# A change to a kernel

A Trainium2 kernel in raw Bass. Each change is traced through the code before it is run; then its result is given, and at the end why.

## The inputs

From the reference program:

~~~python
D_MODEL = 1024
BATCH = 1
SEQ = 256
DEPTH = 2
CHUNK = 64
N_A_LAYERS = DEPTH // 2
N_B_LAYERS = DEPTH - N_A_LAYERS
A_HEADS = 8
A_HEAD_DIM = D_MODEL // A_HEADS
B_HEADS = 16
B_HEAD_DIM = D_MODEL // B_HEADS
LEFT_CHUNKS = 8
BAND = (LEFT_CHUNKS + 1) * CHUNK
REL_MIN = -(CHUNK - 1)
REL_MAX = 256
N_REL = REL_MAX - REL_MIN + 1
ATTN_SCALE = B_HEAD_DIM ** -0.5
N_GROUPS = 4
EXPERTS_PER_GROUP = 8
N_EXPERTS = N_GROUPS * EXPERTS_PER_GROUP
TOP_K = 2
D_EXPERT = 512
MOE_BLOCK = 256
D_PLE = 256
EPS = 1e-6
NEG_INF = -1e30
kernel_name = "yoco_hgrn2_chunkattn_hiermoe"
_drawn_inputs = setup_inputs
def setup_inputs(seed: int = 0) -> dict:
    key = jax.random.key(seed)
    ks = jax.random.split(key, 24)
    f32 = jnp.float32
    D, F, E, G = D_MODEL, D_EXPERT, N_EXPERTS, N_GROUPS
    def nrm(k, shape, scale):
        return jax.random.normal(k, shape, f32) * scale
    def gain(k, shape):
        return 1.0 + 0.05 * jax.random.normal(k, shape, f32)
    return {
        "x": nrm(ks[0], (BATCH, SEQ, D), 1.0),
        "p": nrm(ks[1], (DEPTH, BATCH, SEQ, D_PLE), 1.0),
        "a_w_in": nrm(ks[2], (N_A_LAYERS, D, 4 * D), D ** -0.5),
        "a_lb_logits": nrm(ks[3], (N_A_LAYERS + 1, D), 0.1),
        "a_out_norm": gain(ks[4], (N_A_LAYERS, D)),
        "a_w_o": nrm(ks[5], (N_A_LAYERS, D, D), D ** -0.5),
        "kv_norm": gain(ks[6], (D,)),
        "w_kv": nrm(ks[7], (D, 2 * D), D ** -0.5),
        "b_w_q": nrm(ks[8], (N_B_LAYERS, D, D), D ** -0.5),
        "b_rel_bias": nrm(ks[9], (N_B_LAYERS, B_HEADS, N_REL), 0.5),
        "b_w_o": nrm(ks[10], (N_B_LAYERS, D, D), D ** -0.5),
        "norm_mix": gain(ks[11], (DEPTH, D)),
        "norm_ffn": gain(ks[12], (DEPTH, D)),
        "norm_ple": gain(ks[13], (DEPTH, D)),
        "moe_w_group": nrm(ks[14], (DEPTH, D, G), D ** -0.5),
        "moe_b_group": nrm(ks[15], (DEPTH, G), 0.01),
        "moe_w_expert": nrm(ks[16], (DEPTH, D, E), D ** -0.5),
        "moe_b_expert": nrm(ks[17], (DEPTH, E), 0.01),
        "moe_w_gate": nrm(ks[18], (DEPTH, E, D, F), D ** -0.5),
        "moe_w_up": nrm(ks[19], (DEPTH, E, D, F), D ** -0.5),
        "moe_w_down": nrm(ks[20], (DEPTH, E, F, D), F ** -0.5),
        "ple_w_proj": nrm(ks[21], (DEPTH, D_PLE, D), D_PLE ** -0.5),
        "ple_w_gate": nrm(ks[22], (DEPTH, D, D), D ** -0.5),
        "final_norm": gain(ks[23], (D,)),
    }
def setup_inputs(seed=0):
    import zlib
    import numpy as np
    out = dict(_drawn_inputs(seed))
    spreads = {}
    factors = {'kv_norm': 3.638, 'norm_ple': 3.227, 'moe_b_group': 8.0, 'moe_b_expert': 5.076}
    for name, (base, spread) in spreads.items():
        noise = np.random.default_rng([zlib.crc32(name.encode()), seed]).standard_normal(out[name].shape)
        drawn = base * np.exp(spread * noise) if base else spread * noise
        out[name] = __import__('jax').numpy.asarray(drawn.astype(out[name].dtype))
    for name, factor in factors.items():
        out[name] = (out[name] * factor).astype(out[name].dtype)
    return out
~~~

## The kernel

This version passes the check below. Parts that the changes do not touch are left out, as marked.

~~~python
from contextlib import ExitStack
import concourse.bass as bass
from concourse import mybir
F32 = mybir.dt.float32
F32R = mybir.dt.float32r
I32 = mybir.dt.int32
ALU = mybir.AluOpType
ACT = mybir.ActivationFunctionType
AX = mybir.AxisListType.X
P = 128
D = 1024
SEQ = 256
NT = SEQ // P
NC = D // P
CHUNK = 64
BANK = 512
A_HEADS = 8
HALF_A = A_HEADS // 2
B_HEADS = 16
B_DIM = D // B_HEADS
HALF_B = B_HEADS // 2
ATTN_SCALE = B_DIM ** -0.5
N_REL = 320
D_PLE = 256
GROUPS = 4
PER_GROUP = 8
EXPERTS = GROUPS * PER_GROUP
D_EXPERT = 512
ROUTES = GROUPS + EXPERTS
EPS = 1e-6
MASKED = -1e30
SLOTS = 32
BATCH_E = P // SLOTS
COLS = P // SLOTS
RING = 8
SLOT = NC * BANK
BODY_E = 8
# ... lines 38 to 47 stand in the diff
        self.eng, self.sem, self.base, self.n = eng, sem, base, 0
    def link(self, ins):
        self.n += 1
        ins.then_inc(self.sem, 1)
        self.eng.wait_ge(self.sem, self.base + self.n)
# ... lines 53 to 57 left out
def build(nc, x, p, a_w_in, a_lb_logits, a_out_norm, a_w_o, kv_norm, w_kv, b_w_q, b_rel_bias,
# ... lines 59 to 61 left out
    with ctx:
        def sb(name, shape, dt=F32):
            return ctx.enter_context(nc.sbuf_tensor(name, shape, dt))
        def sem(name):
            return ctx.enter_context(nc.semaphore(name))
        def sems(name):
            return [sem(f"{name}{layer}") for layer in range(2)]
        ring = sb("ring", [P, RING, SLOT])
        xs = sb("xs", [P, NT, D])
# ... lines 71 to 78 stand in the diff
        ones = sb("ones", [P, P])
        causal = sb("causal", [P, P])
# ... lines 81 to 84 left out
        w_route = sb("w_route", [P, 2, NC, ROUTES])
        b_route = sb("b_route", [P, 2, ROUTES])
        gains = sb("gains", [P, 7, NC])
# ... lines 88 to 92 left out
        root = sb("root", [P, NT])
        rstd = sb("rstd", [P, NT])
# ... lines 95 to 98 left out
        def view(at, n):
            return work[:, at:at + n]
# ... lines 101 to 113 left out
        routeT = xs_flat.rearrange("p (c s) -> p c s", c=NC)
# ... lines 115 to 121 left out
        y_sb = view(2176, 1024)
        rank = view(3200, 64).rearrange("p (t e) -> p t e", t=NT)
# ... lines 124 to 129 stand in the diff
        g_max, g_sum, g_w, top1, top2, top_d, top_x, top_s, w_1, w_2 = (
# ... lines 131 to 137 left out
        p_tok = view(4096, 512).rearrange("p (t m) -> p t m", t=NT)
        pT = view(4608, 512).rearrange("p (k s) -> p k s", k=NT)
        sig = view(5120, 1024).rearrange("p (t n) -> p t n", t=NT)
# ... lines 141 to 153 left out
        acc = ctx.enter_context(nc.psum_tensor("acc", [P, NT, D], F32))
        pb = ctx.enter_context(nc.psum_tensor("pb", [P, 4, BANK], F32))
        x_in, small_in, route_in, late_in = sem("x_in"), sem("small_in"), sem("route_in"), sem("late_in")
        p_in = sem("p_in")
        landed = [sem(f"landed{s}") for s in range(RING)]
# ... lines 159 to 165 stand in the diff
        dve_step = sem("dve_step")
# ... lines 167 to 172 stand in the diff
            sem(n) for n in ("exp_done", "kinv_ready", "ktail_ready", "qdec_ready", "v_ready", "og_ready"))
        kt_ps, kt_ready, at_ps, at_ready, kv_ps, st_ready = (
            sem(n) for n in ("kt_ps", "kt_ready", "at_ps", "at_ready", "kv_ps", "st_ready"))
        o_ps, osq_done, oms_ready, oroot_ready, o_ready = (
            sem(n) for n in ("o_ps", "osq_done", "oms_ready", "oroot_ready", "o_ready"))
        ot_ps, ot_ready, added = sem("ot_ps"), sem("ot_ready"), sem("added")
        pt_ps, pt_ready = sem("pt_ps"), sem("pt_ready")
# ... lines 180 to 182 left out
            sems(n) for n in ("pick_ready", "pgt_ps", "pgt_ready", "xg_ps", "xg_ready", "h_ps"))
# ... lines 184 to 191 stand in the diff
        fin_ready = sem("fin_ready")
        def over_d(w):
            return w.rearrange("(p c) n -> p c n", c=NC)
        def over_rows(w):
            return w.rearrange("(c p) n -> p c n", p=P)
# ... lines 197 to 219 stand in the diff
            if src is None:
                return ring[:, s]
            return ring[:, s, 0:src.shape[1] * src.shape[2]].rearrange("p (c n) -> p c n", n=src.shape[2])
        QKV = ((0, 0), (1, 0), (0, 1), (0, 2), (1, 1), (1, 2))
        QKV_BANKS = (0, 2, 0, 2, 0, 0)
        def arrived(eng, key):
            s, value = place[key]
# ... lines 227 to 264 stand in the diff
            return ap.unsqueeze(len(ap.shape)).to_broadcast(list(ap.shape) + [n])
        block = ctx.enter_context(nc.Block())
        @block.sync
        def _(sp):
            def load(key, src):
                sp.dma_start(slot_of(key, src), src).then_inc(landed[place[key][0]], 16)
            def load_expert(layer, i, k):
                e = k // 3
                s = k % RING
                kind = expert_slots(e % BODY_E).index(s)
                if kind < 2:
                    w = (moe_w_gate, moe_w_up)[kind]
                    src = w[layer][i * BODY_E + e].rearrange("(p c) n -> p (c n)", c=NC)
                    dst = ring[:, s, :]
                else:
                    src = moe_w_down[layer][i * BODY_E + e].rearrange("(c p) n -> p c n", p=P)
                    dst = ring[:, s, :].rearrange("p (c n) -> p c n", c=4)
                sp.dma_start(dst, src).then_inc(moe_landed[layer][s], 16)
            def experts(layer, phase, blocks):
                rounds = sp.alloc_register(f"sp_rounds{layer}")
# ... lines 285 to 298 stand in the diff
                            sp.wait_ge(moe_freed[layer], it * BODY_E + (k // 3 + 2))
                            load_expert(layer, i, k + RING)
# ... lines 301 to 333 left out
        def _(pool):
# ... lines 335 to 354 left out
            for la in range(2):
# ... lines 356 to 367 stand in the diff
                act.dma_start(w_route[:, la, :, 0:GROUPS], over_d(moe_w_group[la])).then_inc(route_in, 16)
                act.dma_start(w_route[:, la, :, GROUPS:], over_d(moe_w_expert[la])).then_inc(route_in, 16)
# ... lines 370 to 378 stand in the diff
            norm(0, xs)
            act.wait_ge(lb_ready, 1)
            act.activation(lb[:, 2:4, :], lb[:, 2:4, :], ACT.Exp).then_inc(lbe, 1)
            def gates_f(h):
                for b in range(2):
                    act.wait_ge(pj_ps, 8 * h + b + 1)
                    act.activation(t_key[:, BANK * b:BANK * b + BANK], pb[:, b, :], ACT.Sigmoid).then_inc(sig_done, 1)
# ... lines 386 to 404 stand in the diff
                        act.wait_ge(o_ready, t + 1)
                    act.activation(og_tok[:, t], bank3((3, 0)[t], P), ACT.Silu).then_inc(og_ready, 1)
# ... lines 407 to 414 left out
            def out_squares(h):
                act.wait_ge(ktail_ready, 2)
                for t in range(NT):
                    act.wait_ge(o_ps, 2 * h + t + 1)
                    act.activation(o_sq[:, BANK * t:BANK * t + BANK], pb[:, (3, 0)[t], :],
# ... lines 420 to 455 stand in the diff
                    with act.Fori(0, BODIES) as i:
                        it = r * BODIES + i
                        for b in range(BATCHES):
                            act.wait_ge(pgt_ps[layer], it * BATCHES + (b + 1))
                            act.activation(pick_gT, pb[:, 3, 256:512], ACT.Copy).then_inc(pgt_ready[layer], 1)
                            for e in range(BATCH_E * b, BATCH_E * b + BATCH_E):
# ... lines 462 to 465 left out
                                at = SLOTS * (e % BATCH_E)
                                act.wait_ge(y_ps[layer], it * BODY_E + (e + 1))
                                for g, done in ((0, moe_freed), (1, y_act)):
# ... lines 469 to 477 stand in the diff
                                  ap=[[1, CHUNK], [N_REL, B_HEADS], [1, SEQ]])).then_inc(late_in, 16)
                    act.dma_start(bias[0:CHUNK, :, CHUNK:], bass.AP(tensor=rel.tensor, offset=rel.offset,
                                  ap=[[1, CHUNK], [N_REL, B_HEADS], [1, SEQ - CHUNK]])).then_inc(late_in, 16)
                else:
# ... lines 482 to 502 stand in the diff
                h, kind = QKV[n]
                first = QKV_BANKS[n]
# ... lines 505 to 510 left out
            def exps(n):
# ... lines 512 to 514 left out
                for t, (a, b) in ((1, (0, 256)), (0, (256, 384))):
# ... lines 516 to 547 stand in the diff
            def split(bank, hi, lo, gain=None):
                if gain is None:
                    step.link(dve.tensor_copy(hi, bank))
                    return dve.tensor_tensor(lo, bank, hi.bitcast(F32), ALU.subtract)
                step.link(dve.tensor_tensor(hi, bank, wide(gain, P), ALU.mult))
                for c in range(4):
# ... lines 554 to 571 stand in the diff
            step.link(dve.tensor_tensor(lb[:, 2:4], cols[:, 0:2 * A_HEADS].rearrange("p (r h) -> p r h", r=2),
                                        lb[:, 0].unsqueeze(1).to_broadcast([P, 2, A_HEADS]), ALU.subtract))
# ... lines 574 to 663 left out
            def first_hot(hot, dif, eq, cum):
                step.link(dve.tensor_scalar(eq, dif, 0.0, None, ALU.is_equal))
                m = eq.shape[2]
                for t in range(NT):
                    last = dve.tensor_tensor_scan(cum[:, t], ones[:, 0:m], eq[:, t], 0.0, ALU.mult, ALU.add)
                    step.link(last)
# ... lines 670 to 681 stand in the diff
# ... lines 682 to 724 left out
                with dve.Fori(0, rounds) as r:
# ... lines 726 to 756 left out
# ... lines 757 to 772 stand in the diff
            norm(3, xs)
            transposed(3, G_MIX1)
            dve.wait_ge(qkv_ps, 4)
# ... lines 776 to 816 left out
        def _(pe):
            def inject():
                for t in range(NT):
                    for j in range(2):
                        half = slice(BANK * j, BANK * j + BANK)
                        pe.matmul(acc[:, t, half], ident[:], xs[:, t, half], start=True, stop=True)
            def transposes(stage, n, turn=None, after=None):
                for j in range(2):
                    for t in range(NT):
                        pe.wait_ge(hn_ready, 2 * n + t + 1)
                        if after:
                            after(t, j)
                        for c in range(4):
# ... lines 830 to 832 left out
                            else:
# ... lines 834 to 887 stand in the diff
            pe.wait_ge(const_ready, 1)
            pe.wait_ge(small_in, 16 * 6)
            pe.transpose(pb[:, 3, 0:3 * A_HEADS], rows[:], ident[0:3 * A_HEADS, 0:3 * A_HEADS]).then_inc(cols_ps, 1)
# ... lines 891 to 894 left out
                def free(b):
                    if h == 0:
                        pe.wait_ge(ht_ready, 4)
                    else:
                        pe.wait_ge(kt_ready, 3)
# ... lines 900 to 902 left out
                def free(b):
                    if h and b == 0:
                        pe.wait_ge(sig_done, 4)
                    elif h:
                        pe.wait_ge(st_ready, 1)
# ... lines 908 to 911 left out
                def free(t):
                    if h == 0 and t == 0:
                        pe.wait_ge(sig_done, 2)
                    pe.wait_ge(qdec_ready, 2 * h + 1 + (t if h else 0))
# ... lines 916 to 918 left out
                def free(t):
                    if h == 0:
                        pe.wait_ge(qdec_ready, 2)
                    else:
                        pe.wait_ge(o_ready, t + 1)
# ... lines 924 to 984 left out
                def ready(t):
                    pe.wait_ge(o_ready, 2 * h + t + 1)
                    pe.wait_ge(v_ready, 3 + t)
# ... lines 988 to 1006 left out
# ... lines 1007 to 1028 stand in the diff
                pe.matmul(ranks[:, 0:EXPERTS], before[:], chosen[:, 0], start=True, stop=True)
                pe.matmul(ranks[:, EXPERTS:2 * EXPERTS], ones[:], chosen[:, 0], start=True, stop=False)
                pe.matmul(ranks[:, EXPERTS:2 * EXPERTS], before[:], chosen[:, 1], start=False, stop=True)
# ... lines 1032 to 1037 stand in the diff
                    with pe.Fori(0, BODIES) as i:
# ... lines 1039 to 1042 left out
            def experts(layer, it, b):
# ... lines 1044 to 1091 left out
                for t in range(NT):
                    for j in range(2):
                        last = pe.matmul(acc[:, t, BANK * j:BANK * j + BANK], pick_gT[:, P * t:P * t + P],
                                         y_sb[:, BANK * j:BANK * j + BANK], start=False, stop=True,
# ... lines 1096 to 1120 stand in the diff
            inject()
            transposes(3, 3)
# ... lines 1123 to 1129 stand in the diff
            def q_k(n):
# ... lines 1131 to 1168 left out
                def ready(t):
                    pe.wait_ge(oa_ready, 2 * h + 2)
# ... lines 1171 to 1180 left out
            heads(0)
# ... lines 1182 to 1192 stand in the diff
        'b_w_o', 'norm_mix', 'norm_ffn', 'norm_ple', 'moe_w_group', 'moe_b_group', 'moe_w_expert',
# ... lines 1194 to 1213 left out
~~~

## The check

Each version is built for the chip and then run in the instruction-level simulator with its race detector on. The run must end, and the outputs must be finite and agree with the reference within bounds. A version can fail by a data race, a semaphore race, a deadlock, NaN or inf, wrong values, a read of memory that it has not written, or a refusal by the build. The simulator fills memory that was never written with NaN and refuses most reads of bytes that still belong to an earlier tile. The race detector takes semaphore waits and drains, with what follows from them, as order. Queue order serves between TensorE's matmuls and transposes, except in the row-tile case below; on another engine it does not order a compute instruction's write after an earlier compute instruction's read, whatever the distance. It also counts as data races, when nothing orders them, two engines on one PSUM bank and 32-partition quadrant, reads included; two matmuls from different row tiles of one tiling mode into one bank and quadrant; and two Pool instructions in which different Q7 cores both read or both write the same 16 partitions, the cores being counted from each operand's start partition. A wait on an engine's compute instruction covers its earlier compute instructions. Most reads of SBUF or PSUM bytes last written under another tensor's name are refused, padding included.

## Change 1, to the kernel above

~~~diff
--- before.py
+++ after.py
@@ -38,10 +38,13 @@
 BODY_BLOCKS = 3 * BODY_E
 BODIES = EXPERTS // BODY_E
 BATCHES = BODY_E // BATCH_E
-BLOCKS_A, BLOCKS_B, BLOCKS_C = 10, 11, 3
+BLOCKS_A, BLOCKS_B, BLOCKS_C = 11, 11, 2
+PROJ = 10
 DENSE_RING = RING - 1
-QUARTERS = 4
-QUARTER = SLOT // QUARTERS
+PIECE = BANK
+PIECES = SLOT // PIECE
+SPLIT_BUFS = 4
+FIRST, REST = range(PIECES // 2), range(PIECES // 2, PIECES)
 (G_MIX0, G_MIX1, G_FFN0, G_FFN1, G_PLE0, G_PLE1, G_KV) = range(7)
 class Count:
     def __init__(self, eng, sem, base=0):
@@ -71,8 +74,8 @@
         hn = sb("hn", [P, NT, NC, P])
         hT_hi = sb("hT_hi", [P, NC, SEQ], F32R)
         hT_lo = sb("hT_lo", [P, NC, SEQ], F32R)
-        w_hi = sb("w_hi", [P, 2, QUARTER], F32R)
-        w_lo = sb("w_lo", [P, 2, QUARTER], F32R)
+        w_hi = sb("w_hi", [P, SPLIT_BUFS, PIECE], F32R)
+        w_lo = sb("w_lo", [P, SPLIT_BUFS, PIECE], F32R)
         ident = sb("ident", [P, P])
         flip = sb("flip", [P, P])
         before = sb("before", [P, P])
@@ -124,6 +127,7 @@
         gate = view(3264, 64).rearrange("p (t e) -> p t e", t=NT)
         rank8 = view(3328, 16).rearrange("p (t e) -> p t e", t=NT)
         gate8 = view(3344, 16).rearrange("p (t e) -> p t e", t=NT)
+        dump = view(0, 2048).rearrange("p (t d) -> p t d", t=NT)
         def pair(at, m):
             return view(at, NT * m).rearrange("p (t m) -> p t m", t=NT)
         logit = pair(3360, ROUTES)
@@ -159,7 +163,7 @@
         moe_landed = [[sem(f"moe_landed{la}_{s}") for s in range(RING)] for la in range(2)]
         moe_freed = sems("moe_freed")
         out_done = sem("out_done")
-        hi_ready, lo_ready, quarter_used = sem("hi_ready"), sem("lo_ready"), sem("quarter_used")
+        hi_ready, lo_ready, piece_used = sem("hi_ready"), sem("lo_ready"), sem("piece_used")
         pool_step, const_ready, zeroed, bias_mask = (
             sem("pool_step"), sem("const_ready"), sem("zeroed"), sem("bias_mask"))
         cols_ps, lb_ready, lbe = sem("cols_ps"), sem("lb_ready"), sem("lbe")
@@ -167,6 +171,7 @@
         sq_done, ms_ready, root_ready, hn_ready = (
             sem("sq_done"), sem("ms_ready"), sem("root_ready"), sem("hn_ready"))
         tr_ps, ht_ready = sem("tr_ps"), sem("ht_ready")
+        rstd_ready, normed, wroute_ready = sem("rstd_ready"), sem("normed"), sem("wroute_ready")
         pj_ps, sig_done, f_ready, ln_done, cum_ready, tail_ready = (
             sem(n) for n in ("pj_ps", "sig_done", "f_ready", "ln_done", "cum_ready", "tail_ready"))
         exp_done, kinv_ready, ktail_ready, qdec_ready, v_ready, og_ready = (
@@ -184,8 +189,8 @@
         silu_done, hid_ready, hidT_ps, hidT_ready, y_ps, y_act, y_dve, scat_done, dve_loop = (
             sems(n) for n in ("silu_done", "hid_ready", "hidT_ps", "hidT_ready", "y_ps", "y_act",
                               "y_dve", "scat_done", "dve_loop"))
-        gate_ps, proj_ps, sig_ready, xs_ready = (
-            sem(n) for n in ("gate_ps", "proj_ps", "sig_ready", "xs_ready"))
+        gate_ps, proj_ps, pp_ready, sig_ready, xs_ready = (
+            sem(n) for n in ("gate_ps", "proj_ps", "pp_ready", "sig_ready", "xs_ready"))
         qkv_ps, qkv_ready, s_ps, s_ready, e_ready, pT_ps, pT_ready, oa_ps, oa_ready = (
             sem(n) for n in ("qkv_ps", "qkv_ready", "s_ps", "s_ready", "e_ready", "pT_ps",
                              "pT_ready", "oa_ps", "oa_ready"))
@@ -197,23 +202,24 @@
         blocks_a = [over_d(a_w_in[0][:, s * D + h * 512:s * D + h * 512 + 512])
                     for h in range(2) for s in (1, 0, 2, 3)]
         blocks_a += [over_rows(a_w_o[0][512 * j:512 * j + 512, :]) for j in range(2)]
-        def embedding(layer):
-            gates = [over_d(ple_w_gate[layer][:, 512 * j:512 * j + 512]) for j in range(2)]
-            return gates + [over_rows(ple_w_proj[layer])]
-        blocks_b = embedding(0)
+        def gate_blocks(layer):
+            return [over_d(ple_w_gate[layer][:, 512 * j:512 * j + 512]) for j in range(2)]
+        blocks_a += [over_rows(ple_w_proj[0])]
+        blocks_b = gate_blocks(0)
         blocks_b += [over_d(b_w_q[0][:, 512 * h:512 * h + 512]) for h in range(2)]
         for h in range(2):
             blocks_b += [over_d(w_kv[:, a + 512 * h:a + 512 * h + 512]) for a in (0, D)]
         blocks_b += [over_rows(b_w_o[0][512 * j:512 * j + 512, :]) for j in range(2)]
-        blocks_c = embedding(1)
+        blocks_b += [over_rows(ple_w_proj[1])]
+        blocks_c = gate_blocks(1)
         assert (len(blocks_a), len(blocks_b), len(blocks_c)) == (BLOCKS_A, BLOCKS_B, BLOCKS_C)
         place, uses, dense = {}, [0] * RING, []
         for phase, blocks in (("a", blocks_a), ("b", blocks_b), ("c", blocks_c)):
             for j in range(len(blocks)):
-                s = (j - len(blocks)) % DENSE_RING
+                s = j % DENSE_RING
                 uses[s] += 1
                 place[phase, j] = s, 16 * uses[s]
-                if phase == "a" or j != 2:
+                if j != PROJ:
                     dense.append((phase, j))
         def slot_of(key, src=None):
             s = place[key][0]
@@ -227,38 +233,37 @@
             eng.wait_ge(landed[s], value)
         def wait_used(eng, phase, j):
             if (phase, j) in dense:
-                eng.wait_ge(lo_ready, QUARTERS * (dense.index((phase, j)) + 1))
+                eng.wait_ge(lo_ready, PIECES * (dense.index((phase, j)) + 1))
             else:
-                eng.wait_ge(proj_ps, 4)
+                eng.wait_ge(proj_ps, 4 if phase == "a" else 8)
         def wait_product(eng, phase, j):
-            last_two = dict(a=BLOCKS_A, b=BLOCKS_B, c=BLOCKS_C + 2)[phase] - 2
-            if j >= last_two:
-                eng.wait_ge(added, (3 if phase == "b" else 1) + j - last_two)
+            if phase != "c" and j >= 8:
+                eng.wait_ge(added, (3 if phase == "b" else 1) + j - 8)
             elif phase == "a":
                 eng.wait_ge(pj_ps, 2 * j + 2)
             elif j < 2:
                 eng.wait_ge(gate_ps, (4 if phase == "c" else 0) + 2 * j + 2)
             else:
-                eng.wait_ge(qkv_ps, 2 * (j - 3) + 2)
-        def high(act, key, quarters):
+                eng.wait_ge(qkv_ps, 2 * (j - 2) + 2)
+        def high(act, key, pieces):
             n = dense.index(key)
             arrived(act, key)
-            for u in quarters:
-                k = QUARTERS * n + u
-                m, v = divmod(k - 2, QUARTERS)
-                if m >= 0 and v < QUARTERS - 1:
-                    act.wait_ge(quarter_used, (QUARTERS - 1) * m + v + 1)
+            for u in pieces:
+                k = PIECES * n + u
+                m, v = divmod(k - SPLIT_BUFS, PIECES)
+                if m >= 0 and v < PIECES - 1:
+                    act.wait_ge(piece_used, (PIECES - 1) * m + v + 1)
                 elif m >= 0:
                     wait_product(act, *dense[m])
-                act.activation(w_hi[:, k % 2], ring[:, place[key][0], QUARTER * u:QUARTER * u + QUARTER],
+                act.activation(w_hi[:, k % SPLIT_BUFS], ring[:, place[key][0], PIECE * u:PIECE * u + PIECE],
                                ACT.Copy).then_inc(hi_ready, 1)
         def low(pool, key):
             n = dense.index(key)
-            for u in range(QUARTERS):
-                k = QUARTERS * n + u
+            for u in range(PIECES):
+                k = PIECES * n + u
                 pool.wait_ge(hi_ready, k + 1)
-                pool.tensor_tensor(w_lo[:, k % 2], ring[:, place[key][0], QUARTER * u:QUARTER * u + QUARTER],
-                                   w_hi[:, k % 2].bitcast(F32), ALU.subtract).then_inc(lo_ready, 1)
+                pool.tensor_tensor(w_lo[:, k % SPLIT_BUFS], ring[:, place[key][0], PIECE * u:PIECE * u + PIECE],
+                                   w_hi[:, k % SPLIT_BUFS].bitcast(F32), ALU.subtract).then_inc(lo_ready, 1)
         def bank3(b, m):
             return pb[:, b, :].rearrange("p (a n) -> p a n", n=m)
         def wide(ap, n):
@@ -285,14 +290,14 @@
                 sp.reg_mov(rounds, 1)
                 with sp.Fori(0, rounds) as r:
                     sp.wait_ge(moe_freed[layer], r * EXPERTS + 1)
-                    for k in range(RING):
-                        if k < DENSE_RING:
-                            wait_used(sp, phase, len(blocks) - DENSE_RING + k)
-                        elif layer == 0:
-                            sp.wait_ge(o_ps, 4)
-                        else:
-                            sp.wait_ge(s_ps, B_HEADS)
-                        load_expert(layer, 0, k)
+                    for j in range(len(blocks) - DENSE_RING, len(blocks)):
+                        wait_used(sp, phase, j)
+                        load_expert(layer, 0, place[phase, j][0])
+                    if layer == 0:
+                        sp.wait_ge(o_ps, 4)
+                    else:
+                        sp.wait_ge(s_ps, B_HEADS)
+                    load_expert(layer, 0, DENSE_RING)
                     with sp.Fori(0, BODIES - 1) as i:
                         it = r * BODIES + i
                         for k in range(BODY_BLOCKS):
@@ -356,12 +361,26 @@
                 pool.memset(more_i[:, la:la + 1], 0).then_inc(moe_freed[la], 1)
             pool.memset(view(1024, 1536), 0.0).then_inc(zeroed, 1)
             pool.memset(view(3584, 1024), 0.0).then_inc(zeroed, 1)
-            for j in range(BLOCKS_A):
-                low(pool, ("a", j))
+            for key in dense[:BLOCKS_A - 1]:
+                low(pool, key)
+            pool.wait_ge(small_in, 16 * 6)
+            pool.wait_ge(route_in, 16 * 8)
+            for la, gain in enumerate((G_FFN0, G_FFN1)):
+                pool.tensor_tensor(w_route[:, la], w_route[:, la], wide(gains[:, gain], ROUTES),
+                                   ALU.mult).then_inc(wroute_ready, 1)
+            def normalise(layer):
+                pool.wait_ge(tr_ps, 4 * (1 + 4 * layer) + 4)
+                pool.wait_ge(rstd_ready, 2 + 3 * layer)
+                for t in range(NT):
+                    pool.tensor_scalar(hn[:, t], hn[:, t], rstd[:, t:t + 1], None, ALU.mult).then_inc(normed, 1)
+            normalise(0)
             pool.wait_ge(hn_ready, 6)
             pool.memset(bias[0:CHUNK, :, 0:CHUNK], MASKED).then_inc(bias_mask, 1)
-            for phase, j in dense[BLOCKS_A:]:
-                low(pool, (phase, j))
+            for key in dense[BLOCKS_A - 1:BLOCKS_A + BLOCKS_B - 2]:
+                low(pool, key)
+            normalise(1)
+            for key in dense[BLOCKS_A + BLOCKS_B - 2:]:
+                low(pool, key)
         @block.scalar
         def _(act):
             for la in range(2):
@@ -370,9 +389,15 @@
                 act.dma_start(b_route[:, la, 0:GROUPS], moe_b_group[la].partition_broadcast(P)).then_inc(route_in, 16)
                 act.dma_start(b_route[:, la, GROUPS:], moe_b_expert[la].partition_broadcast(P)).then_inc(route_in, 16)
             def norm(n, src):
-                for t in range(NT):
-                    act.activation(hn[:, t].rearrange("p c q -> p (c q)"), src[:, t], ACT.Square,
+                squares(src, hn[:].rearrange("p t c q -> p t (c q)"))
+                roots(n)
+            def squares(src, dump, ready=None):
+                for t in range(NT):
+                    if ready:
+                        ready(t)
+                    act.activation(dump[:, t], src[:, t], ACT.Square,
                                    accum_out=ssq[:, t:t + 1]).then_inc(sq_done, 1)
+            def roots(n):
                 act.wait_ge(ms_ready, n + 1)
                 act.activation(root[:], ms[:], ACT.Sqrt).then_inc(root_ready, 1)
             act.wait_ge(x_in, 16)
@@ -386,19 +411,19 @@
             def decay_exps(h):
                 act.wait_ge(f_ready, h + 1)
                 act.activation(t_log, t_key, ACT.Ln).then_inc(ln_done, 1)
-                high(act, ("a", 4 * h + 1), (2, 3))
+                high(act, ("a", 4 * h + 1), REST)
                 act.wait_ge(cum_ready, h + 1)
                 act.activation(t_exp, t_cum, ACT.Exp).then_inc(exp_done, 1)
                 act.activation(k_inv, t_cum, ACT.Exp, scale=-1.0).then_inc(exp_done, 1)
                 act.wait_ge(tail_ready, h + 1)
                 act.activation(t_log, t_log, ACT.Exp).then_inc(exp_done, 1)
             def values(h):
-                high(act, ("a", 4 * h + 3), (0, 1))
+                high(act, ("a", 4 * h + 3), FIRST)
                 for t in range(NT):
                     act.wait_ge(pj_ps, 8 * h + 5 + t)
                     act.activation(v_tok[:, t], pb[:, 1 + t, :], ACT.Copy).then_inc(v_ready, 1)
-                high(act, ("a", 4 * h + 3), (2, 3))
-                high(act, ("a", 4 * h + 4), (0, 1))
+                high(act, ("a", 4 * h + 3), REST)
+                high(act, ("a", 4 * h + 4), FIRST)
                 for t in range(NT):
                     act.wait_ge(pj_ps, 8 * h + 7 + t)
                     if h:
@@ -420,36 +445,47 @@
                                    ACT.Square).then_inc(osq_done, 1)
                 act.wait_ge(oms_ready, h + 1)
                 act.activation(o_small[:, 1], o_small[:, 0], ACT.Sqrt).then_inc(oroot_ready, 1)
-            high(act, ("a", 0), range(QUARTERS))
-            high(act, ("a", 1), (0, 1))
+            high(act, ("a", 0), range(PIECES))
+            high(act, ("a", 1), FIRST)
             gates_f(0)
             decay_exps(0)
-            high(act, ("a", 2), range(QUARTERS))
+            high(act, ("a", 2), range(PIECES))
             values(0)
             keys_tail(0)
-            high(act, ("a", 4), (2, 3))
-            high(act, ("a", 5), (0, 1))
+            high(act, ("a", 4), REST)
+            high(act, ("a", 5), FIRST)
             gates_f(1)
             decay_exps(1)
-            high(act, ("a", 6), (0, 1))
+            high(act, ("a", 6), FIRST)
             out_squares(0)
-            high(act, ("a", 6), (2, 3))
+            high(act, ("a", 6), REST)
             values(1)
             keys_tail(1)
-            high(act, ("a", 8), (2, 3))
-            high(act, ("a", 9), (0, 1))
+            high(act, ("a", 8), REST)
+            high(act, ("a", 9), FIRST)
             out_squares(1)
-            high(act, ("a", 9), (2, 3))
+            high(act, ("a", 9), REST)
+            def projected(layer, j):
+                for t in range(NT):
+                    act.wait_ge(proj_ps, 4 * layer + 2 * j + t + 1)
+                    act.activation(xs[:, t, BANK * j:BANK * j + BANK], pb[:, 2 + t, :], ACT.Copy).then_inc(pp_ready, 1)
             def moe(layer):
                 act.wait_ge(added, 2 * layer + 2)
                 act.dma_start(p_tok, p[layer, 0].rearrange("(t q) m -> q t m", q=P)).then_inc(p_in, 16)
-                norm(1 + 3 * layer, acc)
+                squares(acc, dump)
+                stage = 1 + 4 * layer
+                for j in range(2):
+                    act.wait_ge(tr_ps, 4 * stage + 2 * j + 2)
+                    act.activation(routeT[:, 4 * j:4 * j + 4, P:2 * P], bank3(2 + j, P), ACT.Copy).then_inc(ht_ready, 1)
+                roots(1 + 3 * layer)
                 act.wait_ge(pt_ps, layer + 1)
-                act.activation(pT.rearrange("p k s -> p (k s)"), pb[:, 0, :], ACT.Copy).then_inc(pt_ready, 1)
+                act.activation(pT.rearrange("p k s -> p (k s)"), pb[:, 1, :], ACT.Copy).then_inc(pt_ready, 1)
                 act.wait_ge(dif_ready[layer], 1)
                 act.activation(g_exp, g_dif, ACT.Exp).then_inc(rexp_done[layer], 1)
+                projected(layer, 0)
                 act.wait_ge(dif_ready[layer], 2)
                 act.activation(top_x, top_d, ACT.Exp).then_inc(rexp_done[layer], 1)
+                projected(layer, 1)
                 act.wait_ge(rounds_ready[layer], 1)
                 rounds = act.value_load(rounds_i[0:1, layer:layer + 1], min_val=1, max_val=8)
                 with act.Fori(0, rounds) as r:
@@ -469,9 +505,10 @@
                                     act.activation(y_sb[at:at + SLOTS, 256 * g:256 * g + 256],
                                                    pb[SLOTS * g:SLOTS * g + SLOTS, 3, 0:256],
                                                    ACT.Copy).then_inc(done[layer], 1)
-                high(act, ("bc"[layer], 0), (0, 1))
+                high(act, ("bc"[layer], 0), FIRST)
                 act.wait_ge(scat_done[layer], rounds * (BODIES * BATCHES))
-                norm(2 + 3 * layer, acc)
+                squares(acc, dump)
+                roots(2 + 3 * layer)
                 if layer == 0:
                     rel = b_rel_bias[0]
                     act.dma_start(bias[CHUNK:P], bass.AP(tensor=rel.tensor, offset=rel.offset,
@@ -482,21 +519,24 @@
                     act.dma_start(fin_gain, final_norm.partition_broadcast(P)).then_inc(late_in, 16)
             def embed(layer):
                 phase = "bc"[layer]
-                high(act, (phase, 0), (2, 3))
-                high(act, (phase, 1), (0, 1))
+                high(act, (phase, 0), REST)
+                high(act, (phase, 1), FIRST)
                 for j in range(2):
                     for t in range(NT):
                         n = 4 * layer + 2 * j + t
                         act.wait_ge(gate_ps, n + 1)
                         if j:
                             act.wait_ge(xs_ready, n - 1)
-                        act.activation(sig[:, t], pb[:, t, :], ACT.Sigmoid).then_inc(sig_ready, 1)
+                        act.wait_ge(rstd_ready, 3 + 3 * layer)
+                        act.activation(sig[:, t], pb[:, 2 * j + t, :], ACT.Sigmoid,
+                                       scale=rstd[:, t:t + 1]).then_inc(sig_ready, 1)
                     if j == 0:
-                        high(act, (phase, 1), (2, 3))
+                        high(act, (phase, 1), REST)
                 if layer == 0:
-                    high(act, ("b", 3), (0, 1))
-                act.wait_ge(xs_ready, 4 * layer + 4)
-                norm(3 + 3 * layer, xs)
+                    high(act, ("b", 2), FIRST)
+                squares(xs, hn[:].rearrange("p t c q -> p t (c q)"),
+                        lambda t: act.wait_ge(xs_ready, 4 * layer + 3 + t))
+                roots(3 + 3 * layer)
             moe(0)
             embed(0)
             def qkv(n):
@@ -516,32 +556,41 @@
                     last = act.activation(probs[n % 2][:, a:b], score[n % 2][:, a:b], ACT.Exp,
                                           bias=s_neg[:, n, t:t + 1], accum_out=s_sum[:, n, t:t + 1])
                 last.then_inc(e_ready, 1)
-            high(act, ("b", 3), (2, 3))
+            high(act, ("b", 2), REST)
             for n in range(5):
-                high(act, ("b", 4 + n), (0, 1))
+                high(act, ("b", 3 + n), FIRST)
                 qkv(n)
                 if n < 4:
-                    high(act, ("b", 4 + n), (2, 3))
+                    high(act, ("b", 3 + n), REST)
             for n in range(HALF_B):
                 exps(n)
-            high(act, ("b", 8), (2, 3))
-            high(act, ("b", 9), (0, 1))
+            high(act, ("b", 7), REST)
+            high(act, ("b", 8), FIRST)
             qkv(5)
-            high(act, ("b", 9), (2, 3))
-            high(act, ("b", 10), (0, 1))
+            high(act, ("b", 8), REST)
+            high(act, ("b", 9), FIRST)
             for n in range(HALF_B, B_HEADS):
                 exps(n)
-            high(act, ("b", 10), (2, 3))
+            high(act, ("b", 9), REST)
             moe(1)
             embed(1)
         @block.vector
         def _(dve):
             step = Count(dve, dve_step)
-            def norm(n, src, write=True):
+            def mean_square(n):
                 dve.wait_ge(sq_done, 2 * n + 2)
                 dve.tensor_scalar(ms[:], ssq[:], 1.0 / D, EPS, ALU.mult, ALU.add).then_inc(ms_ready, 1)
+            def inverse_root(n):
                 dve.wait_ge(root_ready, n + 1)
-                step.link(dve.reciprocal(rstd[:], root[:]))
+                dve.reciprocal(rstd[:], root[:]).then_inc(rstd_ready, 1)
+                dve.wait_ge(rstd_ready, n + 1)
+            def plain(n):
+                for t in range(NT):
+                    dve.tensor_copy(hn[:, t], acc[:, t].rearrange("p (q c) -> p c q", c=NC)).then_inc(hn_ready, 1)
+                mean_square(n)
+            def norm(n, src, write=True):
+                mean_square(n)
+                inverse_root(n)
                 for t in range(NT if write else 0):
                     dve.tensor_scalar(hn[:, t], src[:, t].rearrange("p (q c) -> p c q", c=NC),
                                       rstd[:, t:t + 1], None, ALU.mult).then_inc(hn_ready, 1)
@@ -554,18 +603,15 @@
                     last = dve.scalar_tensor_tensor(out=lo[:, c], in0=bank[:, c], scalar=gain[:, c:c + 1],
                                                     in1=hi[:, c].bitcast(F32), op0=ALU.mult, op1=ALU.subtract)
                 return last
-            def transposed(stage, gain, whole=None, swap=False):
+            def transposed(stage, gain, swap=False):
                 for j in range(2):
                     for t in range(NT):
                         dve.wait_ge(tr_ps, 4 * stage + 2 * j + t + 1)
                         to = P * (NT - 1 - t if swap else t)
                         at = slice(4 * j, 4 * j + 4), slice(to, to + P)
                         g = gains[:, gain, 4 * j:4 * j + 4]
-                        if whole is None:
-                            ins = split(bank3(2 * t + j, P), hT_hi[:, at[0], at[1]], hT_lo[:, at[0], at[1]], g)
-                        else:
-                            ins = dve.tensor_tensor(whole[:, at[0], at[1]], bank3(2 * t + j, P), wide(g, P), ALU.mult)
-                        ins.then_inc(ht_ready, 1)
+                        split(bank3(2 * t + j, P), hT_hi[:, at[0], at[1]], hT_lo[:, at[0], at[1]],
+                              g).then_inc(ht_ready, 1)
             dve.wait_ge(cols_ps, 1)
             step.link(dve.tensor_copy(cols[:], pb[:, 3, 0:3 * A_HEADS]))
             step.link(dve.tensor_tensor(lb[:, 0], cols[:, 0:A_HEADS], cols[:, A_HEADS:2 * A_HEADS], ALU.max))
@@ -670,12 +716,20 @@
                 step.link(dve.scalar_tensor_tensor(out=hot, in0=cum, scalar=1.0, in1=eq, op0=ALU.is_equal,
                                                    op1=ALU.mult))
             def moe(layer):
-                norm(1 + 3 * layer, acc)
-                transposed(1 + 4 * layer, (G_FFN0, G_FFN1)[layer], whole=routeT)
+                dve.wait_ge(added, 2 * layer + 2)
+                plain(1 + 3 * layer)
+                stage = 1 + 4 * layer
+                for j in range(2):
+                    dve.wait_ge(tr_ps, 4 * stage + 2 * j + 1)
+                    dve.tensor_copy(routeT[:, 4 * j:4 * j + 4, 0:P], bank3(j, P)).then_inc(ht_ready, 1)
+                inverse_root(1 + 3 * layer)
                 dve.wait_ge(route_in, 16 * 8)
                 dve.wait_ge(lg_ps[layer], 1)
-                step.link(dve.tensor_tensor(logit, pb[:, 0, 0:P].rearrange("p (t m) -> p t m", t=NT)[:, :, 0:ROUTES],
-                                            b_route[:, layer].unsqueeze(1).to_broadcast([P, NT, ROUTES]), ALU.add))
+                for t in range(NT):
+                    last = dve.scalar_tensor_tensor(out=logit[:, t], in0=pb[:, 0, 64 * t:64 * t + ROUTES],
+                                                    scalar=rstd[:, t:t + 1], in1=b_route[:, layer],
+                                                    op0=ALU.mult, op1=ALU.add)
+                step.link(last)
                 lg, le = logit[:, :, 0:GROUPS], logit[:, :, GROUPS:]
                 def spread(v, m):
                     return v.to_broadcast([P, NT, m])
@@ -757,16 +811,17 @@
                     after = Count(dve, dve_loop[layer], (r + 1) * (BODIES * links + 1) - 1)
                     after.link(dve.tensor_scalar(rank, rank, -float(SLOTS), None, ALU.add))
                 dve.wait_ge(scat_done[layer], rounds * (BODIES * BATCHES))
-                norm(2 + 3 * layer, acc)
+                plain(2 + 3 * layer)
                 transposed(2 + 4 * layer, (G_PLE0, G_PLE1)[layer])
+                inverse_root(2 + 3 * layer)
             def embed(layer):
+                dve.wait_ge(pp_ready, 4 * layer + 4)
                 for j in range(2):
                     for t in range(NT):
                         n = 4 * layer + 2 * j + t
+                        half = slice(BANK * j, BANK * j + BANK)
                         dve.wait_ge(sig_ready, n + 1)
-                        dve.wait_ge(proj_ps, n + 1)
-                        step.link(dve.tensor_tensor(sig[:, t], sig[:, t], pb[:, 2 + t, :], ALU.mult))
-                        half = slice(BANK * j, BANK * j + BANK)
+                        step.link(dve.tensor_tensor(sig[:, t], sig[:, t], xs[:, t, half], ALU.mult))
                         dve.tensor_tensor(xs[:, t, half], sig[:, t], acc[:, t, half], ALU.add).then_inc(xs_ready, 1)
             moe(0)
             embed(0)
@@ -834,54 +889,51 @@
                                 last = pe.matmul(to, hn[:, t, 4 * j + c], turn[:], start=True, stop=True)
                         last.then_inc(tr_ps, 1)
             def parts(key, u):
-                k = QUARTERS * dense.index(key) + u
+                k = PIECES * dense.index(key) + u
                 pe.wait_ge(lo_ready, k + 1)
-                return ((w_hi[:, k % 2], hT_hi), (w_hi[:, k % 2], hT_lo), (w_lo[:, k % 2], hT_hi))
+                at = k % SPLIT_BUFS
+                return ((w_hi[:, at], hT_hi), (w_hi[:, at], hT_lo), (w_lo[:, at], hT_hi))
             def by_feature(key, banks, free):
                 for b in range(2):
                     free(b)
                 for c in range(NC):
-                    if c % 2 == 0:
-                        three = parts(key, c // 2)
+                    three = parts(key, c)
                     for m in range(4):
-                        at = BANK * (c % 2) + P * m
                         for n, (w, x_t) in enumerate(three):
                             last = pe.matmul(pb[:, banks[m // 2], SEQ * (m % 2):SEQ * (m % 2) + SEQ],
-                                             w[:, at:at + P], x_t[:, c], start=c == 0 and m % 2 == 0 and n == 0,
+                                             w[:, P * m:P * m + P], x_t[:, c],
+                                             start=c == 0 and m % 2 == 0 and n == 0,
                                              stop=c == NC - 1 and n == 2, skip_group_check=True)
                         if c == NC - 1 and m == 1:
                             yield last
-                    if c % 2 and c < NC - 1:
-                        last.then_inc(quarter_used, 1)
+                    if c < NC - 1:
+                        last.then_inc(piece_used, 1)
                 yield last
             def by_token(key, banks, free):
                 for t in range(NT):
                     free(t)
                 for c in range(NC):
-                    if c % 2 == 0:
-                        three = parts(key, c // 2)
+                    three = parts(key, c)
                     for t in range(NT):
-                        at = BANK * (c % 2)
                         for n, (w, x_t) in enumerate(three):
-                            last = pe.matmul(pb[:, banks[t], :], x_t[:, c, P * t:P * t + P], w[:, at:at + BANK],
+                            last = pe.matmul(pb[:, banks[t], :], x_t[:, c, P * t:P * t + P], w,
                                              start=c == 0 and n == 0, stop=c == NC - 1 and n == 2)
                         if c == NC - 1 and t == 0:
                             yield last
-                    if c % 2 and c < NC - 1:
-                        last.then_inc(quarter_used, 1)
+                    if c < NC - 1:
+                        last.then_inc(piece_used, 1)
                 yield last
             def add_mixed(phase, j, h):
                 pe.wait_ge(ot_ready, 2 * h + 2)
-                for c in range(4):
-                    for w, x_t in parts((phase, j), c):
+                for u in range(PIECES):
+                    c, m = divmod(u, 2)
+                    for w, x_t in parts((phase, j), u):
                         for t in range(NT):
-                            for m in range(2):
-                                last = pe.matmul(acc[:, t, BANK * m:BANK * m + BANK],
-                                                 x_t[:, 4 * (h % 2) + c, P * t:P * t + P],
-                                                 w[:, BANK * m:BANK * m + BANK], start=False, stop=True,
-                                                 skip_group_check=True)
-                    if c < 3:
-                        last.then_inc(quarter_used, 1)
+                            last = pe.matmul(acc[:, t, BANK * m:BANK * m + BANK],
+                                             x_t[:, 4 * (h % 2) + c, P * t:P * t + P], w,
+                                             start=False, stop=True, skip_group_check=True)
+                    if u < PIECES - 1:
+                        last.then_inc(piece_used, 1)
                 last.then_inc(added, 1)
             def free_none(b):
                 pass
@@ -1007,22 +1059,34 @@
             turn_mixed(1, a_ready(1), (1, 2))
             add_mixed("a", 9, 1)
             def moe(layer):
-                pe.wait_ge(p_in, 16 * (layer + 1))
-                for k in range(D_PLE // P):
-                    for t in range(NT):
-                        last = pe.transpose(pb[:, 0, SEQ * k + P * t:SEQ * k + P * t + P],
-                                            p_tok[:, t, P * k:P * k + P], ident[:])
-                last.then_inc(pt_ps, 1)
-                pe.wait_ge(pt_ready, layer + 1)
                 stage = 1 + 4 * layer
                 transposes(stage, 1 + 3 * layer)
                 pe.wait_ge(ht_ready, 4 * stage + 4)
-                pe.wait_ge(route_in, 16 * 8)
+                pe.wait_ge(wroute_ready, 2)
                 for t in range(NT):
                     for c in range(NC):
                         last = pe.matmul(pb[:, 0, 64 * t:64 * t + ROUTES], routeT[:, c, P * t:P * t + P],
                                          w_route[:, layer, c], start=c == 0, stop=c == NC - 1)
                 last.then_inc(lg_ps[layer], 1)
+                pe.wait_ge(p_in, 16 * (layer + 1))
+                for k in range(D_PLE // P):
+                    for t in range(NT):
+                        last = pe.transpose(pb[:, 1, SEQ * k + P * t:SEQ * k + P * t + P],
+                                            p_tok[:, t, P * k:P * k + P], ident[:])
+                last.then_inc(pt_ps, 1)
+                pe.wait_ge(pt_ready, layer + 1)
+                key, w_src = (("a", PROJ), blocks_a[PROJ]) if layer == 0 else (("b", PROJ), blocks_b[PROJ])
+                arrived(pe, key)
+                w = slot_of(key, w_src)
+                def embedding_half(j):
+                    for t in range(NT):
+                        if j:
+                            pe.wait_ge(pp_ready, 4 * layer + t + 1)
+                        for k in range(D_PLE // P):
+                            last = pe.matmul(pb[:, 2 + t, :], pT[:, k, P * t:P * t + P],
+                                             w[:, k, BANK * j:BANK * j + BANK], start=k == 0, stop=k == 1)
+                        last.then_inc(proj_ps, 1)
+                embedding_half(0)
                 pe.wait_ge(chosen_ready[layer], 1)
                 pe.wait_ge(const_ready, 6)
                 ranks = pb[:, 1]
@@ -1032,6 +1096,9 @@
                 pe.matmul(ranks[:, 2 * EXPERTS:3 * EXPERTS], ones[:], chosen[:, 0], start=True, stop=False)
                 pe.matmul(ranks[:, 2 * EXPERTS:3 * EXPERTS], ones[:], chosen[:, 1], start=False,
                           stop=True).then_inc(rk_ps[layer], 1)
+                embedding_half(1)
+                pe.wait_ge(pp_ready, 4 * layer + 4)
+                pe.wait_ge(normed, 2 * layer + 2)
                 pe.wait_ge(rounds_ready[layer], 1)
                 rounds = pe.value_load(rounds_i[0:1, layer:layer + 1], min_val=1, max_val=8)
                 with pe.Fori(0, rounds) as r:
@@ -1096,25 +1163,12 @@
                                          skip_group_check=True)
                 last.then_inc(scat_done[layer], 1)
             def embed(layer):
-                phase, blocks = ("b", blocks_b) if layer == 0 else ("c", blocks_c)
                 stage = 2 + 4 * layer
                 transposes(stage, 2 + 3 * layer)
                 pe.wait_ge(ht_ready, 4 * stage + 4)
                 for j in range(2):
-                    def free(t, j=j):
-                        if j:
-                            pe.wait_ge(sig_ready, 4 * layer + t + 1)
-                    for last in by_token((phase, j), (0, 1), free):
+                    for last in by_token(("bc"[layer], j), (2 * j, 2 * j + 1), free_none):
                         last.then_inc(gate_ps, 1)
-                    arrived(pe, (phase, 2))
-                    w = slot_of((phase, 2), blocks[2])
-                    for t in range(NT):
-                        if j:
-                            pe.wait_ge(xs_ready, 4 * layer + t + 1)
-                        for k in range(D_PLE // P):
-                            last = pe.matmul(pb[:, 2 + t, :], pT[:, k, P * t:P * t + P],
-                                             w[:, k, BANK * j:BANK * j + BANK], start=k == 0, stop=k == 1)
-                        last.then_inc(proj_ps, 1)
             moe(0)
             embed(0)
             pe.wait_ge(xs_ready, 4)
@@ -1123,7 +1177,7 @@
             def project_qkv(n, free):
                 kind, first = QKV[n][1], QKV_BANKS[n]
                 project = by_token if kind == 2 else by_feature
-                for last in project(("b", 3 + n), (first, first + 1), free):
+                for last in project(("b", 2 + n), (first, first + 1), free):
                     last.then_inc(qkv_ps, 1)
             def after_evac(count):
                 return lambda b: pe.wait_ge(qkv_ready, count + b)
@@ -1182,11 +1236,11 @@
             pe.wait_ge(s_ready, 8)
             project_qkv(5, free_none)
             turn_mixed(2, b_ready(0), (2, 3))
-            add_mixed("b", 9, 2)
+            add_mixed("b", 8, 2)
             pe.wait_ge(qkv_ready, 12)
             heads(1)
             turn_mixed(3, b_ready(1), (2, 3))
-            add_mixed("b", 10, 3)
+            add_mixed("b", 9, 3)
             moe(1)
             embed(1)
 _INS = ['x', 'p', 'a_w_in', 'a_lb_logits', 'a_out_norm', 'a_w_o', 'kv_norm', 'w_kv', 'b_w_q', 'b_rel_bias',
~~~

### Trace

1. Hunks in order.
- Constants: `BLOCKS_A, BLOCKS_B, BLOCKS_C = 11, 11, 2`, `PROJ = 10`; quarters of 1024 become pieces of 512, with four split buffers.
- `w_hi`/`w_lo` become `[P, 4, 512]`.
- `dump = view(0, 2048)` is added on `work`.
- Semaphores `piece_used`, `rstd_ready`, `normed`, `wroute_ready`, `pp_ready`.
- Block lists: `ple_w_proj` moves to a10 and b10; slots become `j % DENSE_RING`.
- `wait_used`, `wait_product`, `high`, `low` are re-indexed.
- SP: the first expert loads follow the order of the last seven dense blocks.
- Pool: scales `w_route` by gains and `hn` by `rstd`.
- ACT: `norm` splits into `squares` and `roots`; ACT evacuates half of `routeT` and the embedding projection into `xs`; the sigmoid takes `scale=rstd`.
- DVE: `plain` copies raw `acc` into `hn` before the mean square; logits are scaled by `rstd`.
- PE: piece loops, logits before the `p` transposes, the projection inside `moe`, gate banks `2*j, 2*j+1`.

2. Split buffers. Size: 2·1024 = 2048 elements before, 4·512 = 2048 now, so no growth. In `high`, block n and piece u give k = 8n+u. For k = 0..3, k−4 is negative, so there is no wait. For k = 4, m = 0, v = 0 waits `piece_used` ≥ 1. For k = 11, m = 0, v = 7 takes `wait_product`. PE increments `piece_used` for c < 7, seven per dense block, matching `(PIECES - 1) * m + v + 1`. `add_mixed` increments it for u < 7, also seven. The counts close.

3. Blocks and slots. `dense` has 10 from a, 10 from b and 2 from c. Pool slices `[:10]`, `[10:20]`, `[20:]` cover them. The a10 block lies in slot 3 and is released by `proj_ps` ≥ 4, b10 by 8. SP loads experts after a4..a10, into slots 4,5,6,0,1,2,3, then slot 7. Slot 3 needs `embedding_half(1)`, which PE issues before the expert loop, so no cycle appears. `wait_product` for b2 gives `qkv_ps` ≥ 2, matching `("b", 2 + n)`; b8 and b9 give `added` ≥ 3 and 4.

4. `rstd_ready` counts. `norm(0)` gives 1, `moe(0)` gives 2 and 3, `norm(3)` gives 4, `moe(1)` gives 5 and 6. Pool waits 2 and 5, ACT waits 3 and 6. One engine increments it. Is `rstd` overwritten while Pool still reads it? PE waits `normed`, then runs the experts, and DVE waits `scat_done` before the next `inverse_root`. That path closes it.

5. Router transposes. Bank is `2*t + j`. DVE evacuates banks 0 and 1 on `tr_ps` 4·stage+1 and +3; ACT evacuates banks 2 and 3 on +2 and +4. The engines are on distinct banks. The two engines add four to `ht_ready` and PE waits for all of them, `4 * stage + 4`, so no partial count is relied on here.

6. `acc` in `moe(0)`. ACT runs:
`act.wait_ge(added, 2 * layer + 2)`
then the `p_tok` DMA issue, then `squares(acc, dump)`, whose body is `act.activation(dump[:, t], src[:, t], ACT.Square, ...)`. The argument `ready` is `None`, so there is no further wait.
DVE runs:
`dve.wait_ge(added, 2 * layer + 2)`
`plain(1 + 3 * layer)`, whose first instructions are
`dve.tensor_copy(hn[:, t], acc[:, t].rearrange("p (q c) -> p c q", c=NC)).then_inc(hn_ready, 1)`
and only afterwards `mean_square(n)` with its wait on `sq_done`.
`acc` is `[P, NT, D]` fp32 in PSUM: 4 KiB per partition for each t, so two banks per t. Both engines read all 128 partitions of the two banks of t = 0, then those of t = 1.

7. Does something order these reads? Both waits are met by the same second `added` increment of PE. ACT waits on nothing from `plain` before its squares: its next waits are `tr_ps` 4·1+2, after both activations are issued. DVE's wait on `sq_done` ≥ 4 comes after both copies. The chain `hn_ready` → PE transposes → `tr_ps` → ACT leads to instructions after the squares. The chain `sq_done` → `mean_square` leads to instructions after the copies. Neither direction has an edge.
Before the change, `norm` waited `sq_done` at `2 * n + 2` ahead of its read of `acc`, so ACT's reads came first. The edit moved the read ahead of that wait.

8. Are two reads harmless? The Trainium skill's PSUM page says ScalarE read against VectorE read on one bank and quadrant raises `PSUM_COLLISION`, and colliding readers mostly get wrong data. The check likewise counts reads. So the conflict is real, on `acc[:, 0]` banks and again on `acc[:, 1]`.

9. The second site is the same: after `scat_done[layer]` ACT runs `squares(acc, dump)` while DVE runs `plain(2 + 3 * layer)`, both released by the same wait value. It repeats in layer 1.

10. Remaining places. `projected` writes `xs`, which also holds `routeT`; PE issues the projection after the logit matmuls that read `routeT`, and ACT waits `proj_ps`, so that write is ordered. DVE's product reads `xs[:, t, half]` and `step.link` completes before the sum overwrites it. Whether another expert-loop view lies on `xs_flat` is in lines left out. Projection banks 2 and 3 are reused for j = 1 only after `pp_ready` 4·layer+t+1. Bank 1 is rewritten by the rank matmuls after `pt_ready`. Gates use banks 0,1 then 2,3 after `ht_ready` closes the transposed reads.

11. Does a deadlock come earlier? ACT's `projected(layer, 0)` follows `dif_ready` 1 and needs `embedding_half(0)`, which needs `pt_ready`; ACT issues that earlier, after `roots`. `roots` needs `ms_ready`, issued by DVE right after the copies. No cycle closes.

12. Forecast: counts, space and slots hold in the printed lines. The unordered ACT and DVE reads of the `acc` banks are met first, in `moe(0)`, and have no ordering path on any schedule. The detector should report a PSUM data race.

Verdict before the run: it fails with a data race (chance of passing: 4 in 100).

### Result

The version failed with a data race.

~~~text
PsumBankConflict: PSUM bank conflict (core 0): Activation READ(acc) and the earlier DVE READ(acc) both use PSUM bank 0, partitions 0-31, and nothing orders them: the earlier instruction is DVE instruction #135 and engine Activation is only synchronized with DVE instructions through #134.
Prior Instruction I-2068 : DVE TensorCopy wait:S[added]>=2 out=[dt.float32@hn_set:[[2048, 128], [1, 1024]]] in=[dt.float32@acc_set:[[2048, 128], [1, 8], [8, 128]]]  update:S[hn_ready]++1
Current Instruction I-1219 : ACT Activation out=[dt.float32@work_set:[[6450, 128], [1, 1024]], dt.float32@ssq_set:[[2, 128], [1, 1]]] in=[dt.float32@acc_set:[[2048, 128], [1, 1024]], 0, 1, 0] func=ActivationFunctionType.Square  update:S[sq_done]++1
~~~

## Trying a fix

Steps 6 to 9 found this: DVE #135, `plain`'s copy, and ACT's Square both read bank 0; ACT is synchronized only through #134. ACT must follow each copy through `hn_ready`. Pool's `bias` memset, also released by `hn_ready`, must then wait for `sq_done`: `bias` likely shares `work` with `dump`.

~~~diff
--- before.py
+++ after.py
@@ -376,4 +376,5 @@
             normalise(0)
             pool.wait_ge(hn_ready, 6)
+            pool.wait_ge(sq_done, 6)
             pool.memset(bias[0:CHUNK, :, 0:CHUNK], MASKED).then_inc(bias_mask, 1)
             for key in dense[BLOCKS_A - 1:BLOCKS_A + BLOCKS_B - 2]:
@@ -473,5 +474,5 @@
                 act.wait_ge(added, 2 * layer + 2)
                 act.dma_start(p_tok, p[layer, 0].rearrange("(t q) m -> q t m", q=P)).then_inc(p_in, 16)
-                squares(acc, dump)
+                squares(acc, dump, lambda t: act.wait_ge(hn_ready, 2 * (1 + 3 * layer) + t + 1))
                 stage = 1 + 4 * layer
                 for j in range(2):
@@ -508,5 +509,5 @@
                 high(act, ("bc"[layer], 0), FIRST)
                 act.wait_ge(scat_done[layer], rounds * (BODIES * BATCHES))
-                squares(acc, dump)
+                squares(acc, dump, lambda t: act.wait_ge(hn_ready, 2 * (2 + 3 * layer) + t + 1))
                 roots(2 + 3 * layer)
                 if layer == 0:
~~~

Each square now follows the copy of the same `acc` half, in both layers and at both sites. The copies need no ACT result, so no cycle closes. `sq_done` reaches 6 after norm 2, before ACT needs Pool's b pieces. No space is added. The remaining risk is a hidden fault: `dump` or the early write of `xs` may meet a view in the left-out lines. Chance of passing: 73 in 100.

The patched version passed the check.

The run confirms that the patched version passes with ACT's squares behind DVE's copies; it was not run on a chip. The patch cures the fault at both sites and keeps the early copies. It gives up the overlap of each square with the copy of the same `acc` half. Pool's `sq_done` wait rests on a guess at left-out lines, and no run tested it alone. "The copies need no ACT result" is too wide: `scat_done` follows ACT's `pick_gT` evacuation, and the routing before it needs the squares of the norm before. What keeps a cycle from closing is that no copy needs a square that waits for it.

## Why change 1 failed

The deciding rule, from the check's own text and the PSUM page, is that two engines on one bank and quadrant conflict, reads included. Before the change DVE's `norm` waited for `sq_done` ahead of its read of `acc`, and that wait protected both sites.

A chip would be harmed whenever the streams overlap: that page measured ScalarE-read with VectorE-read raising `PSUM_COLLISION`, mostly with wrong data.

The trace in hindsight. Steps 6 to 8 decided it: the shared `added` wait, the missing edge in both directions, and reads counting as a conflict.

The second site, in step 9, has the same missing edge but was not run to a report; the patched version orders it too. Step 10 left the views on `xs_flat` to unprinted lines. The patch does not touch `projected`, and the patched version passed, which makes a fault there unlikely, for the check only. Step 11's finding of no earlier deadlock agrees with both results.

To carry over. When a change moves one engine's PSUM access ahead of a semaphore wait, look for another engine reading or writing the same bank and quadrant, and find the edge that still orders the two accesses.
